# A change to a kernel

A Trainium2 kernel in Tile for eight cores. Each change is traced through the code before it is run; then its result is given, and at the end why.

## The inputs

From the reference program:

~~~python
D_MODEL = 1024
BATCH = 1
SEQ = 1024
DEPTH = 1
HEAD_DIM = 64
NA_HEADS = 8
NA_WIDTH = NA_HEADS * HEAD_DIM
NA_KR_MAX = 8
NA_KC = 16
GRID_W = 64
WG_HEADS = 8
WG_KV_HEADS = 2
WG_WIDTH = WG_HEADS * HEAD_DIM
WG_KV_WIDTH = WG_KV_HEADS * HEAD_DIM
WINDOW = 128
WG_BLOCK = 128
N_EXPERTS = 16
EC_CAPACITY_FACTOR = 2
D_FF = 2048
IN_SPLITS = (NA_WIDTH, NA_WIDTH, NA_WIDTH, WG_WIDTH, WG_KV_WIDTH, WG_KV_WIDTH, D_MODEL, D_MODEL)
IN_WIDTH = sum(IN_SPLITS)
LN_EPS = 1e-5
DN_ALPHA = (2 * DEPTH) ** 0.25
DN_BETA = (8 * DEPTH) ** -0.25
NEG_INF = -1e30
kernel_name = "hybrid_natten_wgqa_ecmoe_deepnorm"
_drawn_inputs = setup_float32
def setup_float32(seed: int = 0) -> dict:
    key = jax.random.key(0)
    ks = jax.random.split(key, 17)
    f = jnp.float32
    nrm = lambda k, shape, s: jax.random.normal(k, shape, f) * s
    L = DEPTH
    return {
        "x": nrm(ks[0], (BATCH, SEQ, D_MODEL), 1.0),
        "w_in": nrm(ks[1], (L, D_MODEL, IN_WIDTH), D_MODEL ** -0.5),
        "b_in": nrm(ks[2], (L, IN_WIDTH), 0.01),
        "rpb": nrm(ks[3], (L, NA_HEADS, 2 * NA_KR_MAX - 1, 2 * NA_KC - 1), 0.02),
        "sink": nrm(ks[4], (L, WG_HEADS), 0.5),
        "w_branch_a": nrm(ks[5], (L, NA_WIDTH, D_MODEL), DN_BETA * NA_WIDTH ** -0.5),
        "w_branch_b": nrm(ks[6], (L, WG_WIDTH, D_MODEL), DN_BETA * WG_WIDTH ** -0.5),
        "w_out": nrm(ks[7], (L, D_MODEL, D_MODEL), DN_BETA * D_MODEL ** -0.5),
        "ln1_g": 1.0 + nrm(ks[8], (L, D_MODEL), 0.02),
        "ln1_b": nrm(ks[9], (L, D_MODEL), 0.01),
        "w_router": nrm(ks[10], (L, D_MODEL, N_EXPERTS), D_MODEL ** -0.5),
        "w_gate": nrm(ks[11], (L, N_EXPERTS, D_MODEL, D_FF), D_MODEL ** -0.5),
        "w_up": nrm(ks[12], (L, N_EXPERTS, D_MODEL, D_FF), D_MODEL ** -0.5),
        "w_down": nrm(ks[13], (L, N_EXPERTS, D_FF, D_MODEL), DN_BETA * D_FF ** -0.5),
        "ln2_g": 1.0 + nrm(ks[14], (L, D_MODEL), 0.02),
        "ln2_b": nrm(ks[15], (L, D_MODEL), 0.01),
    }
def setup_float32(seed=0):
    import zlib
    import numpy as np
    out = dict(_drawn_inputs(seed))
    spreads = {}
    factors = {'b_in': 8.0,
     'rpb': 43.795,
     'sink': 8.0,
     'ln1_g': 2.751,
     'ln1_b': 5.488,
     'ln2_g': 8.262,
     'ln2_b': 16.474}
    for name, (base, spread) in spreads.items():
        noise = np.random.default_rng([zlib.crc32(name.encode()), seed]).standard_normal(out[name].shape)
        drawn = base * np.exp(spread * noise) if base else spread * noise
        out[name] = __import__('jax').numpy.asarray(drawn.astype(out[name].dtype))
    for name, factor in factors.items():
        out[name] = (out[name] * factor).astype(out[name].dtype)
    return out
def setup_inputs():
    return {k: jnp.asarray(v).astype(jnp.bfloat16) for k, v in setup_float32(0).items()}
~~~

## The kernel

This version passes the check below.

~~~python
import numpy as np
import ml_dtypes
from concourse import mybir
import concourse.bass as bass
from concourse.kernels.custom_comms import mesh
BF = mybir.dt.bfloat16
F32 = mybir.dt.float32
I32 = mybir.dt.int32
Op = mybir.AluOpType
Act = mybir.ActivationFunctionType
X = mybir.AxisListType.X
G8 = [list(range(8))]
NEG = -1e30
ALPHA = 2.0 ** 0.25
KS = [0, 8, 24, 32]
def input_shard_spec():
    A = ("core_a", "core_b", "hbm")
    return {
        "w_gate": (None, A, None, None),
        "w_up": (None, A, None, None),
        "w_down": (None, A, None, None),
    }
def _bf(a):
    return np.ascontiguousarray(a).astype(ml_dtypes.bfloat16)
def _na_masks():
    row = np.full((128, 2, 12), NEG, np.float32)
    col = np.full((128, 4, 32), NEG, np.float32)
    for rr in range(8):
        for cc in range(16):
            q = rr * 16 + cc
            for h in range(2):
                r = 8 * h + 7 - rr
                r0 = min(max(r - 4, 0), 8)
                kr = 4 * h + np.arange(12)
                row[q, h][(kr >= r0) & (kr < r0 + 8)] = 0.0
            for w in range(4):
                c = 16 * w + 15 - cc
                c0 = min(max(c - 8, 0), 48)
                kc = KS[w] + np.arange(32)
                col[q, w][(kc >= c0) & (kc < c0 + 16)] = 0.0
    return np.concatenate([row.reshape(128, 24), col.reshape(128, 128)], 1)
def _wg_bias():
    q = np.arange(128)[:, None]
    s = np.arange(384)[None] - 128
    d = np.abs(s - q).astype(np.float32)
    out = np.zeros((8, 128, 384), np.float32)
    for h in range(8):
        out[h] = np.where(d <= 128, -(2.0 ** -(h + 1)) * d, NEG)
    return out
def kernel(tc, ins, outs):
    nc = tc.nc
    out = outs[0]
    c_ident = nc.inline_tensor(_bf(np.eye(128)), name="c_ident")
    c_mask = nc.inline_tensor(_bf(_na_masks()), name="c_mask")
    c_wgb = nc.inline_tensor(_bf(_wg_bias()), name="c_wgb")
    c_iota = nc.inline_tensor(_bf(np.tile(np.arange(128.0)[None], (128, 1))), name="c_iota")
    tok = np.arange(128)[:, None, None] + 128 * np.arange(8)[None, :, None] + np.zeros((1, 1, 2))
    c_idx = nc.inline_tensor((1023 - tok).astype(np.int32).reshape(128, 16), name="c_idx")
    sel = (np.arange(48)[:, None] % 16 == np.arange(16)[None]).astype(np.float32)
    c_sel = nc.inline_tensor(_bf(sel), name="c_sel")
    rtab_d = nc.dram_tensor("rtab", (4736,), BF, kind="Internal")
    def open_pool(**kw):
        cm = tc.sbuf_pool(**kw)
        return cm, cm.__enter__()
    def close(cm):
        cm.__exit__(None, None, None)
    psum_cm = tc.psum_pool(name="ps", bufs=1)
    ps = psum_cm.__enter__()
    def mm_tile():
        return ps.tile([128, 512], F32, name="mm", tag="mm", bufs=4)
    def tr_tile(shape=(128, 1024), dt=BF, name="tr"):
        return ps.tile(list(shape), dt, name=name, tag="tr", bufs=2)
    def acc_tile(shape=(128, 512), dt=F32, name="acc", tag=None):
        acc_flip[0] ^= 1
        return ps.tile(list(shape), dt, name=name, tag=tag or ("accA", "accB")[acc_flip[0]], bufs=1)
    flip = [0]
    acc_flip = [0]
    def evac(o, i):
        flip[0] ^= 1
        if flip[0]:
            nc.vector.tensor_copy(o, i)
        else:
            nc.scalar.copy(o, i)
    fl = lambda a: a.rearrange("p a b -> p (a b)")
    sp_order = tc.manual_schedule(engines={mybir.EngineType.SP, mybir.EngineType.PE})
    sp_order.__enter__()
    cmP, P = open_pool(name="persist", bufs=1)
    cmR1, R1 = open_pool(name="ring1", bufs=1)
    cmB, B = open_pool(name="poolB", side="right", bufs=1)
    cmA, A = open_pool(name="poolA", bufs=1)
    pid = nc.sync.partition_id()
    gpid = nc.gpsimd.partition_id()
    xv = ins["x"][0].rearrange("(t p) d -> t p d", p=128)
    wv = ins["w_in"][0].rearrange("(k p) c -> p k c", p=128)
    bv = ins["b_in"][0].rearrange("(c o) -> c o", o=1)
    ident_t = P.tile([128, 128], BF, name="ident")
    ident = ident_t[:]
    zrow = A.tile([1, 512], BF, name="zrow")
    nc.gpsimd.memset(zrow[:], 0.0)
    nc.sync.dma_start(out=rtab_d[512:512 + 3720], in_=ins["rpb"][0].rearrange("h i j -> (h i j)"))
    nc.gpsimd.dma_start(out=rtab_d[0:512].rearrange("(o n) -> o n", o=1), in_=zrow[:])
    nc.gpsimd.dma_start(out=rtab_d[4232:4736].rearrange("(o n) -> o n", o=1), in_=zrow[:, 0:504])
    nc.scalar.dma_start(out=ident, in_=c_ident[:, :])
    warm = P.tile([1, 8], F32, name="warm")
    nc.vector.memset(warm[:], 0.0)
    nc.scalar.activation(warm[:, 0:4], warm[:, 4:8], Act.Exp)
    xs = [R1.tile([128, 1024], BF, name=f"x{t}", offset=16384 + 2048 * t) for t in range(8)]
    wqk = R1.tile([128, 8, 384], BF, name="wqk", offset=32768)
    wg = A.tile([128, 8, 256], BF, name="wg")
    bcol = A.tile([128, 3], F32, name="bcol")
    bgc = A.tile([128, 2], F32, name="bgc")
    kvh = pid // 4
    offs = [pid * 64, pid * 64 + 1536, pid * 64 + 512, kvh * 64 + 2048, pid * 64 + 1024, kvh * 64 + 2176]
    for t in (1, 3, 4, 6):
        nc.scalar.dma_start(out=xs[t][:], in_=xv[t])
    for t in (0, 2):
        nc.sync.dma_start(out=xs[t][:], in_=xv[t])
    for i, o in enumerate(offs):
        nc.sync.dma_start(out=wqk[:, :, i * 64:(i + 1) * 64], in_=wv[:, :, bass.ds(o, 64)])
    gsk = R1.tile([128, 1024], BF, name="gsk", offset=38912)
    skew = bass.AP(rtab_d, 512 - 140, [[465, 8], [31, 8], [1, 16], [1, 513]])
    for r in range(8):
        nc.sync.dma_start(out=gsk[r * 16:(r + 1) * 16, 0:513],
                          in_=skew[bass.ds(pid, 1), r].rearrange("o c m -> (o c) m"))
    for t in (5, 7):
        nc.sync.dma_start(out=xs[t][:], in_=xv[t])
    gkvh = gpid // 4
    goffs = [gpid * 64, gpid * 64 + 1536, gpid * 64 + 512, gkvh * 64 + 2048, gpid * 64 + 1024, gkvh * 64 + 2176]
    for i, o in enumerate(goffs):
        nc.gpsimd.dma_start(out=bcol[64 * (i % 2):64 * (i % 2) + 64, i // 2:i // 2 + 1], in_=bv[bass.ds(o, 64), :])
    for i in range(2):
        nc.gpsimd.dma_start(out=bgc[:, i:i + 1], in_=bv[bass.ds(gpid * 128 + 2304 + 1024 * i, 128), :])
    nmask = A.tile([128, 152], BF, name="nmask")
    nc.sync.dma_start(out=nmask[:], in_=c_mask[:, :])
    wgb = A.tile([128, 384], BF, name="wgb")
    nc.sync.dma_start(out=wgb[:], in_=c_wgb[bass.ds(pid, 1)].rearrange("o p k -> (o p) k"))
    skc = A.tile([128, 1], BF, name="skc")
    nc.sync.dma_start(out=skc[:], in_=ins["sink"][0:1, bass.ds(pid, 1)].broadcast_to([128, 1]))
    for i in range(2):
        nc.sync.dma_start(out=wg[:, :, i * 128:(i + 1) * 128], in_=wv[:, :, bass.ds(pid * 128 + 2304 + 1024 * i, 128)])
    xo = B.tile([128, 1024], BF, name="xo")
    nc.sync.dma_start(out=xo[:], in_=ins["x"][0, bass.ds(pid * 128, 128), :])
    wab = B.tile([128, 8, 1024], BF, name="wab")
    for k in range(0, 8, 4):
        nc.sync.dma_start(out=wab[0:64, k:k + 4], in_=ins["w_branch_a"][0].rearrange("(h p) d -> p h d", p=64)[:, k:k + 4])
        nc.sync.dma_start(out=wab[64:128, k:k + 4], in_=ins["w_branch_b"][0].rearrange("(h p) d -> p h d", p=64)[:, k:k + 4])
    wo = B.tile([128, 8, 1024], BF, name="wo")
    for k in range(0, 8, 2):
        nc.sync.dma_start(out=wo[:, k:k + 2, :], in_=ins["w_out"][0].rearrange("(k p) d -> p k d", p=128)[:, k:k + 2, :])
    gb = P.tile([128, 4, 1024], BF, name="gb")
    for i, n in enumerate(["ln1_g", "ln1_b", "ln2_g", "ln2_b"]):
        nc.sync.dma_start(out=gb[:, i, :], in_=ins[n][0:1, :].broadcast_to([128, 1024]))
    wr = B.tile([128, 8, 16], BF, name="wr")
    nc.sync.dma_start(out=wr[:], in_=ins["w_router"][0].rearrange("(k p) e -> p k e", p=128))
    iota = P.tile([128, 128], BF, name="iota")
    nc.sync.dma_start(out=iota[:], in_=c_iota[:, :])
    idx = P.tile([128, 16], I32, name="idx")
    nc.sync.dma_start(out=idx[:], in_=c_idx[:, :])
    sel48 = P.tile([48, 16], BF, name="sel48")
    nc.sync.dma_start(out=sel48[:], in_=c_sel[:, :])
    ones = P.tile([128, 128], BF, name="ones")
    nc.vector.memset(ones[:], 1.0)
    mhalfc = P.tile([128, 1], BF, name="mhalfc")
    nc.vector.memset(mhalfc[:], -0.5)
    mhalf = P.tile([128, 1], F32, name="mhalf")
    nc.vector.memset(mhalf[:], -0.5)
    pieces = []
    for e in range(2):
        for j in range(4):
            for n in ("w_gate", "w_up"):
                pieces.append((e, n, j, ins[n][0, e].rearrange("(k p) f -> p k f", p=128)[:, :, 512 * j:512 * (j + 1)]))
        for j in range(4):
            pieces.append((e, "w_down", j, ins["w_down"][0, e].rearrange("(c p) f -> p c f", p=128)[:, 4 * j:4 * (j + 1), :]))
    W = {}
    gate_n = [0]
    scr = P.tile([1, 64], BF, name="scr")
    def sp_wait(ap):
        g = gate_n[0]
        gate_n[0] += 1
        nc.sync.dma_start(out=scr[0:1, g:g + 1], in_=ap)
    last = []
    def load_piece(i, pool, tag):
        e, n, j, src = pieces[i]
        shp = [128, 8, 512] if n != "w_down" else [128, 4, 1024]
        if pool is R1:
            wt = pool.tile(shp, BF, name=f"w{i}", tag=tag, offset=8192 * int(tag[1:]))
        else:
            wt = pool.tile(shp, BF, name=f"w{i}", tag=tag)
        h = shp[1] // 2
        nc.sync.dma_start(out=wt[:, 0:h, :], in_=src[:, 0:h, :])
        nc.sync.dma_start(out=wt[:, h:, :], in_=src[:, h:, :])
        W[(e, n, j)] = wt
        last.append(wt)
        if len(last) > 1:
            sp_wait(last[-2][0:1, 0, 0:1])
    N1, N2 = 7, 7
    for i in range(2):
        load_piece(i, R1, f"s{i}")
    bna = A.tile([128, 8, 12, 32], BF, name="bna")
    g2 = A.tile([128, 2, 12, 48], BF, name="g2")
    ga = gsk[:]
    for h in range(2):
        i0 = 4 * (1 - h)
        nc.gpsimd.tensor_tensor(g2[:, h, :, 0:48], bass.AP(ga.tensor, ga.offset + 31 * i0, [list(ga.ap[0]), [31, 12], [1, 48]]),
                                nmask[:, 12 * h:12 * h + 12].unsqueeze(2).broadcast_to([128, 12, 48]), Op.add)
        for w in range(4):
            j0 = 16 + KS[w] - 16 * w
            eng = nc.gpsimd if w % 2 else nc.vector
            eng.tensor_tensor(bna[:, 4 * h + w], g2[:, h, :, j0:j0 + 32],
                              nmask[:, 24 + 32 * w:56 + 32 * w].unsqueeze(1).broadcast_to([128, 12, 32]), Op.add)
    bq8 = A.tile([128, 1], F32, name="bq8")
    nc.vector.tensor_scalar(bq8[:], bcol[:, 0:1], 0.125, None, Op.mult)
    nsk = A.tile([128, 1], F32, name="nsk")
    nc.vector.tensor_scalar(nsk[:], skc[:], -1.0, None, Op.mult)
    SW = [A.tile([128, 385], F32, name=f"sw{i}") for i in range(4)]
    for i in range(4):
        nc.vector.tensor_copy(SW[i][:, 0:1], nsk[:])
    xT = R1.tile([128, 8, 1024], BF, name="xT", offset=40960)
    kT_ = A.tile([128, 1024], BF, name="kT_")
    qwg = A.tile([128, 1024], BF, name="qwg")
    vwT = A.tile([128, 1024], BF, name="vwT")
    vnT = A.tile([64, 4, 16, 32], BF, name="vnT")
    qna = A.tile([64, 8, 8, 16], BF, name="qna")
    vwg = A.tile([128, 8, 64], BF, name="vwg")
    vna = A.tile([128, 4, 4, 64], BF, name="vna")
    def turn_x(t):
        pt = tr_tile()
        for k in range(8):
            nc.tensor.transpose(pt[:, k * 128:(k + 1) * 128], xs[t][:, k * 128:(k + 1) * 128], ident)
        o_, i_ = xT[:, :, t * 128:(t + 1) * 128], pt[:].rearrange("p (k c) -> p k c", k=8)
        if t in (1, 4, 6):
            nc.scalar.copy(o_, i_)
        else:
            nc.vector.tensor_copy(o_, i_)
    def project(hf, g):
        s = slice(hf * 512, (hf + 1) * 512)
        pm = mm_tile()[:]
        for k in range(8):
            nc.tensor.matmul(pm, wqk[:, k, g * 128:(g + 1) * 128], xT[:, k, s], start=(k == 0), stop=(k == 7))
        if g == 0:
            nc.vector.tensor_scalar(qna[:, hf * 4:hf * 4 + 4, ::-1, ::-1].rearrange("p w r c -> p r w c"),
                                    pm[0:64].rearrange("p (r w c) -> p r w c", r=8, w=4),
                                    bcol[0:64, 0:1], 0.125, Op.add, Op.mult)
            nc.scalar.activation(qwg[64:128, s], pm[64:128], Act.Identity, bias=bq8[64:128], scale=0.125)
        elif g == 1:
            nc.scalar.activation(kT_[:, s], pm, Act.Identity, bias=bcol[:, 1:2], scale=1.0)
        else:
            nc.vector.tensor_scalar(vwT[64:128, s], pm[64:128], bcol[64:128, 2:3], None, Op.add)
            pv_ = pm[0:64].rearrange("p (r c) -> p r c", c=64)
            for w in range(4):
                o_ = vnT[:, w, 8 * hf:8 * hf + 8, :]
                i_ = pv_[:, :, KS[w]:KS[w] + 32]
                if w % 2:
                    nc.scalar.activation(o_, i_, Act.Identity, bias=bcol[0:64, 2:3], scale=1.0)
                else:
                    nc.vector.tensor_scalar(o_, i_, bcol[0:64, 2:3], None, Op.add)
    for t in range(4):
        turn_x(t)
    for g in range(3):
        project(0, g)
        turn_x(4 + g)
    turn_x(7)
    for g in range(3):
        project(1, g)
    for i in range(2, 5):
        load_piece(i, R1, f"s{i}")
    for hf in range(2):
        pt = tr_tile()
        pt2 = tr_tile()
        for n in range(4):
            nc.tensor.transpose(pt[:, n * 64:(n + 1) * 64], vwT[64:128, (4 * hf + n) * 128:(4 * hf + n + 1) * 128],
                                ident[64:128, 64:128])
        for w in range(4):
            for g in range(2):
                c = 2 * w + g
                nc.tensor.transpose(pt2[:, c * 64:(c + 1) * 64],
                                    vnT[:, w, 8 * hf + 4 * g:8 * hf + 4 * g + 4, :].rearrange("p a b -> p (a b)"),
                                    ident[0:64, 0:64])
        nc.vector.tensor_copy(fl(vwg[:, 4 * hf:4 * hf + 4]), pt[:, 0:256])
        nc.scalar.copy(vna[:, :, 2 * hf:2 * hf + 2, :], pt2[:, 0:512].rearrange("p (w g d) -> p w g d", w=4, g=2))
    KTg = kT_[:].rearrange("p (r c) -> p r c", c=64)
    yT = A.tile([128, 1024], BF, name="yT")
    yTg = yT[:].rearrange("p (r c) -> p r c", c=64)
    th = [A.tile([128, 8, 128], BF, name=f"th{g}") for g in range(2)]
    thR = [B.tile([128, 8, 128], BF, name=f"thR{g}") for g in range(2)]
    bgh = A.tile([128, 2], F32, name="bgh")
    nc.vector.tensor_scalar(bgh[:], bgc[:], 0.5, None, Op.mult)
    def gate_part(g, hf, ks):
        if ks[0] == 0:
            gps[(g, hf)] = acc_tile(tag="accB")
        pm = gps[(g, hf)]
        for k in ks:
            nc.tensor.matmul(pm[:], wg[:, k, g * 128:(g + 1) * 128], xT[:, k, hf * 512:(hf + 1) * 512],
                             start=(k == 0), stop=(k == 7))
        if ks[-1] == 7:
            nc.scalar.activation(th[g][:, 4 * hf:4 * hf + 4, :], pm[:].rearrange("p (a b) -> p a b", a=4), Act.Tanh,
                                 bias=bgh[:, g:g + 1], scale=0.5)
    def gate_exchange(g):
        mesh.tile_mesh_alltoall_device(tc, thR[g][:], th[g][:], replica_groups=G8, stream="gates")
    gps = {}
    at = {}
    def keys(n):
        lo, hi = max(n - 1, 0), min(n + 1, 7)
        return lo, (hi - lo + 1) * 128
    def scores(n):
        h, w = n // 4, n % 4
        lo, nkey = keys(n)
        b0 = 128 if n == 0 else 0
        SN, S = mm_tile()[:, 0:384], mm_tile()[:, 0:nkey]
        nc.tensor.matmul(SN.rearrange("p (a b) -> p a b", b=32), qna[:, n].rearrange("p r c -> p (r c)"),
                         KTg[0:64, 4 * h:4 * h + 12, KS[w]:KS[w] + 32], start=True, stop=True)
        nc.tensor.matmul(S, qwg[64:128, n * 128:(n + 1) * 128], kT_[64:128, lo * 128:lo * 128 + nkey],
                         start=True, stop=True)
        SNx = A.tile([128, 384], F32, name="snx", tag="snx", bufs=4)
        for kind, sc, bias, Sx, nk, o in (
                ("N", SN, bna[:, n].rearrange("p a b -> p (a b)"), SNx, 384, 0),
                ("W", S, wgb[:, b0:b0 + nkey], SW[n % 4], nkey, 1)):
            negm = A.tile([128, 1], F32, name="negm", tag="negm", bufs=6)
            nc.vector.tensor_tensor_reduce(Sx[:, o:o + nk], sc, bias, -1.0, nsk[:] if o else 3.0e38, Op.add, Op.min, negm[:])
            pr = A.tile([128, 385], BF, name="pr", tag="pr", bufs=6)
            rs = A.tile([128, 1], F32, name="rs", tag="rs", bufs=6)
            nc.scalar.activation(pr[:, 0:o + nk], Sx[:, 0:o + nk], Act.Exp, bias=negm[:], scale=-1.0, accum_out=rs[:])
            ri = A.tile([128, 1], F32, name="ri", tag="ri", bufs=6)
            nc.vector.reciprocal(ri[:], rs[:])
            dg = A.tile([128, 128], BF, name="dg", tag="dg", bufs=6)
            (nc.vector if n == 7 else nc.gpsimd).tensor_scalar(dg[:], ident, ri[:], None, Op.mult)
            at[(n, kind)] = [pr, dg, nk, o]
    def turn(n):
        for kind in "NW":
            pr, dg, nk, o = at[(n, kind)]
            ptt = tr_tile((128, 512), F32)
            for j in range(nk // 128):
                nc.tensor.matmul(ptt[:, j * 128:(j + 1) * 128], pr[:, o + j * 128:o + (j + 1) * 128], dg[:],
                                 start=True, stop=True)
            pT = A.tile([128, 384], BF, name="pT", tag="pT", bufs=4)
            if kind == "N" or n % 4 == 3:
                nc.vector.tensor_copy(pT[:, 0:nk], ptt[:, 0:nk])
            else:
                nc.scalar.copy(pT[:, 0:nk], ptt[:, 0:nk])
            at[(n, kind)] = pT
    def values(n):
        h, w = n // 4, n % 4
        lo, nkey = keys(n)
        if w == 0:
            at["acc"] = acc_tile(tag="accA")
        acc = at["acc"]
        pN, pW = at[(n, "N")], at[(n, "W")]
        for j in range(3):
            nc.tensor.matmul(acc[0:64, w * 128:(w + 1) * 128], vna[:, w, h + j, :], pN[:, j * 128:(j + 1) * 128],
                             start=(j == 0), stop=(j == 2))
        for j in range(nkey // 128):
            nc.tensor.matmul(acc[64:128, w * 128:(w + 1) * 128], vwg[:, lo + j, :], pW[:, j * 128:(j + 1) * 128],
                             start=(j == 0), stop=(j == nkey // 128 - 1))
        if w == 3:
            for half in range(2):
                nc.vector.tensor_copy(
                    yTg[0:64, 8 * h:8 * h + 8, 32 * half:32 * half + 32].rearrange("p r (w c) -> p w r c", w=2),
                    acc[0:64, 256 * half:256 * half + 256].rearrange("p (w r c) -> p w r c", w=2, c=16)[:, :, ::-1, ::-1])
            nc.scalar.copy(yT[64:128, h * 512:(h + 1) * 512], acc[64:128, :])
    for n in range(10):
        if n < 8:
            scores(n)
        if n < 4:
            gate_part(0, n // 2, range(4 * (n % 2), 4 * (n % 2) + 4))
        if n == 3:
            gate_exchange(0)
        if n >= 2:
            values(n - 2)
        if 1 <= n <= 8:
            turn(n - 1)
    rec = B.tile([128, 8, 128], BF, name="rec")
    mesh.tile_mesh_alltoall_device(tc, rec[:], yT[:].rearrange("p (s f) -> p s f", s=8), replica_groups=G8)
    gate_part(1, 0, range(8))
    gate_part(1, 1, range(8))
    gate_exchange(1)
    close(cmA)
    cmR2, R2 = open_pool(name="ring2", bufs=1, reuse_waits="tile")
    sp_wait(rec[0:1, 0, 0:1])
    sp_wait(thR[1][0:1, 0, 0:1])
    for i in range(5, N1):
        load_piece(i, R1, f"s{i}")
    for i in range(N1, N1 + 2):
        load_piece(i, R2, f"s{i}")
    mixT = B.tile([128, 8, 128], BF, name="mixT")
    for c4 in range(2):
        pa, pb = mm_tile()[:], mm_tile()[:]
        for c in range(4):
            cc = c4 * 4 + c
            for h in range(8):
                nc.tensor.matmul(pa[:, c * 128:(c + 1) * 128], wab[0:64, h, cc * 128:(cc + 1) * 128], rec[0:64, h, :],
                                 start=(h == 0), stop=(h == 7))
                nc.tensor.matmul(pb[:, c * 128:(c + 1) * 128], wab[64:128, h, cc * 128:(cc + 1) * 128], rec[64:128, h, :],
                                 start=(h == 0), stop=(h == 7))
        ta = B.tile([128, 4, 128], BF, name="ta", tag="ta", bufs=2)
        tb = B.tile([128, 4, 128], BF, name="tb", tag="tb", bufs=2)
        v4 = lambda a: a.rearrange("p (a b) -> p a b", a=4)
        nc.vector.scalar_tensor_tensor(ta[:], thR[0][:, c4 * 4:c4 * 4 + 4, :], 1.0, v4(pa), Op.add, Op.mult)
        nc.vector.scalar_tensor_tensor(tb[:], thR[1][:, c4 * 4:c4 * 4 + 4, :], 1.0, v4(pb), Op.add, Op.mult)
        nc.vector.tensor_tensor(mixT[:, c4 * 4:c4 * 4 + 4, :], ta[:], tb[:], Op.add)
    res = B.tile([128, 1024], F32, name="res")
    st = B.tile([128, 4, 6], F32, name="st")
    pys = [acc_tile(), acc_tile(), tr_tile((128, 512), F32), tr_tile((128, 512), F32)]
    for k4 in range(2):
        for q in range(4):
            for k in range(4 * k4, 4 * k4 + 4):
                nc.tensor.matmul(pys[q][:, 0:256], mixT[:, k, :], wo[:, k, q * 256:(q + 1) * 256],
                                 start=(k == 0), stop=(k == 7))
    for q in range(4):
        s = slice(q * 256, (q + 1) * 256)
        nc.vector.scalar_tensor_tensor(res[:, s], xo[:, s], 2.0 * ALPHA, pys[q][:, 0:256], Op.mult, Op.add)
        nc.vector.bn_stats(st[:, q, :], res[:, s])
    def ln(pool, src, stats, eps, gi, dst, nm, done=None):
        mv = pool.tile([128, 2], F32, name=f"mv{nm}")
        nc.vector.bn_aggr(mv[:], stats)
        ve = pool.tile([128, 1], F32, name=f"ve{nm}")
        nc.vector.tensor_scalar(ve[:], mv[:, 1:2], eps, None, Op.add)
        rstd = pool.tile([128, 1], F32, name=f"rstd{nm}")
        nc.gpsimd.tensor_tensor(rstd[:], ve[:], mhalf[:], Op.pow)
        sl = [slice(0, 512), slice(512, 1024)]
        for s in sl:
            nc.vector.scalar_tensor_tensor(src[:, s], src[:, s], mv[:, 0:1], gb[:, gi, s], Op.subtract, Op.mult)
        for i, s in enumerate(sl):
            nc.vector.scalar_tensor_tensor(dst(i), src[:, s], rstd[:], gb[:, gi + 1, s], Op.mult, Op.add)
            if done:
                done(i)
    x1b = P.tile([128, 1024], BF, name="x1b")
    ln(B, res, fl(st[:]), 4e-5, 0, lambda i: x1b[:, 512 * i:512 * i + 512], "1")
    x1T = B.tile([128, 8, 128], BF, name="x1T")
    for k4 in range(2):
        pt = tr_tile()
        for k in range(4):
            nc.tensor.transpose(pt[:, k * 128:(k + 1) * 128], x1b[:, (4 * k4 + k) * 128:(4 * k4 + k + 1) * 128], ident)
        if k4:
            nc.scalar.copy(fl(x1T[:, 4:8]), pt[:, 0:512])
        else:
            nc.vector.tensor_copy(fl(x1T[:, 0:4]), pt[:, 0:512])
    pl = acc_tile()
    for k in range(8):
        nc.tensor.matmul(pl[:, 0:16], x1T[:, k, :], wr[:, k, :], start=(k == 0), stop=(k == 7))
    nm = B.tile([128, 1], F32, name="nm")
    nc.vector.tensor_reduce(nm[:], pl[:, 0:16], X, Op.max, negate=True)
    aff = B.tile([128, 16], F32, name="aff")
    rsum = B.tile([128, 1], F32, name="rsum")
    nc.scalar.activation(aff[:], pl[:, 0:16], Act.Exp, bias=nm[:], scale=1.0, accum_out=rsum[:])
    rinv = B.tile([128, 1], F32, name="rinv")
    nc.vector.reciprocal(rinv[:], rsum[:])
    nc.vector.tensor_scalar(aff[:], aff[:], rinv[:], None, Op.mult)
    af = P.tile([128, 8, 2], F32, name="af")
    mesh.tile_mesh_alltoall_device(tc, af[:], aff[:].rearrange("p (s f) -> p s f", s=8), replica_groups=G8)
    close(cmB)
    cmL, L = open_pool(name="late", side="right", bufs=1, reuse_waits="tile")
    xall = L.tile([128, 8, 1024], BF, name="xall")
    mesh.tile_mesh_allgather_device(tc, xall[:], x1b[:], "R p f -> S p R f", replica_groups=G8)
    sp_wait(xall[0:1, 0, 0:1])
    for i in range(N1 + 2, N1 + N2):
        load_piece(i, R2, f"s{i}")
    aff16 = af[:].rearrange("p a b -> p (a b)")
    key = P.tile([128, 16], F32, name="key")
    nc.vector.tensor_scalar(key[:], aff16, 1e-30, None, Op.add)
    ki = key[:].bitcast(I32)
    nc.vector.scalar_tensor_tensor(ki, ki, -1024, idx[:], Op.bitwise_and, Op.bitwise_or)
    def split3(src, nm):
        a3 = P.tile([128, 3, 16], BF, name=f"a3{nm}")
        r1 = P.tile([128, 16], F32, name=f"r1{nm}")
        nc.vector.tensor_copy(a3[:, 0, :], src)
        nc.vector.tensor_tensor(a3[:, 1, :], src, a3[:, 0, :], Op.subtract)
        nc.vector.tensor_tensor(r1[:], src, a3[:, 0, :], Op.subtract)
        nc.vector.tensor_tensor(a3[:, 2, :], r1[:], a3[:, 1, :], Op.subtract)
        return a3
    k3 = split3(key[:], "k")
    pt = tr_tile()
    nc.tensor.transpose(pt[0:48, 0:128], k3[:].rearrange("p a b -> p (a b)"), ident)
    kT = P.tile([48, 128], BF, name="kT")
    nc.vector.tensor_copy(kT[:], pt[0:48, 0:128])
    nkey = P.tile([128, 16], F32, name="nkey")
    nc.vector.tensor_scalar(nkey[:], key[:], -1.0, None, Op.mult)
    krow = L.tile([128, 2, 1024], F32, name="krow")
    ACT_T = (1, 3, 5)
    ORDER = (0, 1, 2, 3, 4, 5, 6, 7)
    radj = P.tile([128, 8], F32, name="radj")
    for t in range(8):
        nc.gpsimd.memset(radj[:, t:t + 1], 64.0 * len(ACT_T) - (0.5 if t in ACT_T else 0.0))
    oh = P.tile([128, 8, 2, 128], BF, name="oh")
    xinT = P.tile([128, 8, 2, 128], BF, name="xinT")
    gate = P.tile([128, 2], F32, name="gate")
    ghalf = P.tile([128, 2], F32, name="ghalf")
    ohT = P.tile([128, 8, 2, 128], BF, name="ohT")
    cs = {}
    def key_rows(e):
        pm = [mm_tile(), mm_tile()]
        for hf in range(2):
            for q in range(4):
                i = (hf * 4 + q) * 2 + e
                nc.tensor.matmul(pm[hf][:, q * 128:(q + 1) * 128], sel48[:, i:i + 1].broadcast_to([48, 128]), kT[:],
                                 start=True, stop=True)
        nc.vector.tensor_copy(krow[:, e, 0:512], pm[0][:])
        nc.scalar.copy(krow[:, e, 512:1024], pm[1][:])
    def compare(e):
        for t in ORDER:
            ct = L.tile([128, 1024], BF, name=f"c{e}_{t}", tag=f"c{t}")
            sc = slice(2 * t + e, 2 * t + e + 1)
            if t in ACT_T:
                nc.scalar.activation(ct[:], krow[:, e, :], Act.Sign, bias=nkey[:, sc], scale=1.0)
            else:
                nc.vector.tensor_scalar(ct[:], krow[:, e, :], key[:, sc], None, Op.is_lt)
            cs[(e, t)] = ct
    def rank_onehot(e):
        parts = [(0, 1, 2), (4, 3, 6), (5, 7)]
        prs = [acc_tile(), acc_tile(), mm_tile()]
        for pr, ts in zip(prs, parts):
            for j in range(8):
                for t in ts:
                    nc.tensor.matmul(pr[:, j:j + 1], cs[(e, t)][:, j * 128:(j + 1) * 128],
                                     mhalfc[:] if t in ACT_T else ones[:, 0:1], start=(t == ts[0]), stop=(t == ts[-1]))
        ra = P.tile([128, 8], F32, name=f"ra{e}")
        nc.vector.tensor_tensor(ra[:], prs[0][:, 0:8], radj[:], Op.add)
        nc.vector.tensor_tensor(ra[:], prs[1][:, 0:8], ra[:], Op.add)
        nc.vector.tensor_tensor(ra[:], prs[2][:, 0:8], ra[:], Op.add)
        for j in range(8):
            (nc.gpsimd if j >= 6 else nc.vector).tensor_scalar(oh[:, j, e, :], iota[:], ra[:, j:j + 1], None, Op.is_equal)
    def gather(e):
        for k4 in range(2):
            pm = mm_tile()
            for k in range(4):
                kk = k4 * 4 + k
                for j in range(8):
                    nc.tensor.matmul(pm[:, k * 128:(k + 1) * 128], xall[:, j, kk * 128:(kk + 1) * 128],
                                     oh[:, j, e, :], start=(j == 0), stop=(j == 7))
            evac(xinT[:, k4 * 4:k4 * 4 + 4, e, :], pm[:].rearrange("p (a b) -> p a b", a=4))
    def slots(e, g3):
        pg = acc_tile()
        for j in range(8):
            nc.tensor.matmul(pg[:, 0:3], oh[:, j, e, :], g3[:, :, 2 * j + e], start=(j == 0), stop=(j == 7))
        nc.vector.tensor_reduce(gate[:, e:e + 1], pg[:, 0:3], X, Op.add)
        pt = tr_tile()
        for j in range(8):
            nc.tensor.transpose(pt[:, j * 128:(j + 1) * 128], oh[:, j, e, :], ident)
        nc.vector.tensor_copy(ohT[:, :, e, :], pt[:].rearrange("p (a b) -> p a b", a=8))
    oe = P.tile([128, 2, 2, 512], BF, name="oe")
    hTs = [P.tile([128, 16, 128], BF, name=f"hT{e}") for e in range(2)]
    def gate_up(e, j):
        pgu = [mm_tile()[:], mm_tile()[:]]
        for i, n in enumerate(("w_gate", "w_up")):
            w_ = W[(e, n, j)]
            for c in range(4):
                for k in range(8):
                    nc.tensor.matmul(pgu[i][:, c * 128:(c + 1) * 128], w_[:, k, c * 128:(c + 1) * 128], xinT[:, k, e, :],
                                     start=(k == 0), stop=(k == 7))
        tg = P.tile([128, 512], BF, name="tg", tag="tg", bufs=2)
        nc.scalar.activation(tg[:], pgu[0], Act.Tanh, scale=0.5)
        sg = P.tile([128, 512], BF, name="sg", tag="sg", bufs=2)
        nc.vector.scalar_tensor_tensor(sg[:], tg[:], 1.0, pgu[0], Op.add, Op.mult)
        nc.vector.tensor_tensor(fl(hTs[e][:, 4 * j:4 * j + 4, :]), sg[:], pgu[1], Op.mult)
    ET = mybir.EngineType
    with tc.manual_schedule(engines={ET.DVE, ET.Activation}):
        key_rows(0)
        compare(0)
        key_rows(1)
        rank_onehot(0)
        compare(1)
        gather(0)
        gate_up(0, 0)
        rank_onehot(1)
        gate_up(0, 1)
        gather(1)
        g3 = split3(aff16, "g")
        slots(0, g3)
        slots(1, g3)
        nc.vector.tensor_scalar(ghalf[:], gate[:], 0.5, None, Op.mult)
    close(cmL)
    cmM, M = open_pool(name="moe", side="right", bufs=1, reuse_waits="tile")
    ohA = M.tile([128, 8, 2, 128], BF, name="ohA")
    mesh.tile_mesh_alltoall_device(tc, ohA[:].rearrange("p r e f -> p r (e f)"), ohT[:].rearrange("p r e f -> p r (e f)"),
                                   replica_groups=G8)
    for i in range(N1 + N2, 24):
        s = i % (N1 + N2)
        load_piece(i, R1 if s < N1 else R2, f"s{s}")
    oall = {}
    def down(e, hf):
        po = acc_tile()
        for c in range(16):
            nc.tensor.matmul(po[:], hTs[e][:, c, :], W[(e, "w_down", c // 4)][:, c % 4, hf * 512:(hf + 1) * 512],
                             start=(c == 0), stop=(c == 15))
        nc.scalar.activation(oe[:, e, hf, :], po[:], Act.Copy, scale=ghalf[:, e:e + 1])
        oall[(e, hf)] = M.tile([128, 8, 512], BF, name=f"oall{e}{hf}", tag=f"oall{e}{hf}")
        mesh.tile_mesh_allgather_device(tc, oall[(e, hf)][:], oe[:, e, hf, :], "R p f -> S p R f", replica_groups=G8)
    gate_up(0, 2)
    gate_up(0, 3)
    gate_up(1, 0)
    down(0, 0)
    down(0, 1)
    for j in range(1, 4):
        gate_up(1, j)
    pc = [None, None]
    for hf in range(2):
        pc[hf] = tr_tile((128, 512), F32)
        for r in range(8):
            nc.tensor.matmul(pc[hf][:], ohA[:, r, 0, :], oall[(0, hf)][:, r, :], start=(r == 0), stop=False)
    down(1, 0)
    down(1, 1)
    r2 = M.tile([128, 1024], F32, name="r2")
    st2 = M.tile([128, 2, 6], F32, name="st2")
    for hf in range(2):
        s = slice(hf * 512, (hf + 1) * 512)
        for r in range(8):
            nc.tensor.matmul(pc[hf][:], ohA[:, r, 1, :], oall[(1, hf)][:, r, :], start=False, stop=(r == 7))
        nc.vector.scalar_tensor_tensor(r2[:, s], x1b[:, s], ALPHA, pc[hf][:], Op.mult, Op.add)
        nc.vector.bn_stats(st2[:, hf, :], r2[:, s])
    ob = [M.tile([128, 512], BF, name=f"ob{i}") for i in range(2)]
    ov = out[0].rearrange("(r p) d -> p r d", p=128)
    def send(i):
        fin = M.tile([128, 8, 512], BF, name=f"fin{i}", tag=f"oall0{i}")
        mesh.tile_mesh_allgather_device(tc, fin[:], ob[i][:], "R p f -> S p R f", replica_groups=G8)
        nc.scalar.dma_start(out=ov[:, :, 512 * i:512 * i + 512], in_=fin[:])
    ln(M, r2, fl(st2[:]), 1e-5, 2, lambda i: ob[i][:], "2", send)
    sp_order.__exit__(None, None, None)
    for c in (cmM, cmR2, cmR1, cmP, psum_cm):
        close(c)
~~~

## The check

Each version is built for the chip and then run in the instruction-level simulator with its race detector on. The run must end, and the outputs must be finite and agree with the reference within bounds. A version can fail by a data race, a semaphore race, a deadlock, NaN or inf, wrong values, a read of memory that it has not written, or a refusal by the build. The simulator fills memory that was never written with NaN and refuses most reads of bytes that still belong to an earlier tile. Tile gives a tile its slot at its first write; tiles of one tag take their slots in the order in which the code first writes them, while other ready work may be reordered; a deadlock over slots is found when the kernel is built. The race detector takes semaphore waits and drains, with what follows from them, as order. Queue order serves between TensorE's matmuls and transposes, except in the row-tile case below; on another engine it does not order a compute instruction's write after an earlier compute instruction's read, whatever the distance. It also counts as data races, when nothing orders them, two engines on one PSUM bank and 32-partition quadrant, reads included; two matmuls from different row tiles of one tiling mode into one bank and quadrant; and two Pool instructions in which different Q7 cores both read or both write the same 16 partitions, the cores being counted from each operand's start partition. A wait on an engine's compute instruction covers its earlier compute instructions. Most reads of SBUF or PSUM bytes last written under another tensor's name are refused, padding included.

## Change 1, to the kernel above

~~~diff
--- before.py
+++ after.py
@@ -3,6 +3,8 @@
 from concourse import mybir
 import concourse.bass as bass
 from concourse.kernels.custom_comms import mesh
+from concourse.libnrt import PhysicalAddress
+from concourse.replica_groups import get_dma_mask_from_physical, logical_to_physical_core_id
 BF = mybir.dt.bfloat16
 F32 = mybir.dt.float32
 I32 = mybir.dt.int32
@@ -409,20 +411,18 @@
         s = slice(q * 256, (q + 1) * 256)
         nc.vector.scalar_tensor_tensor(res[:, s], xo[:, s], 2.0 * ALPHA, pys[q][:, 0:256], Op.mult, Op.add)
         nc.vector.bn_stats(st[:, q, :], res[:, s])
-    def ln(pool, src, stats, eps, gi, dst, nm, done=None):
+    def ln(pool, src, stats, eps, gi, dst, nm, cuts=((0, 512), (512, 512))):
         mv = pool.tile([128, 2], F32, name=f"mv{nm}")
         nc.vector.bn_aggr(mv[:], stats)
         ve = pool.tile([128, 1], F32, name=f"ve{nm}")
         nc.vector.tensor_scalar(ve[:], mv[:, 1:2], eps, None, Op.add)
         rstd = pool.tile([128, 1], F32, name=f"rstd{nm}")
         nc.gpsimd.tensor_tensor(rstd[:], ve[:], mhalf[:], Op.pow)
-        sl = [slice(0, 512), slice(512, 1024)]
+        sl = [slice(lo, lo + n) for lo, n in cuts]
         for s in sl:
             nc.vector.scalar_tensor_tensor(src[:, s], src[:, s], mv[:, 0:1], gb[:, gi, s], Op.subtract, Op.mult)
         for i, s in enumerate(sl):
             nc.vector.scalar_tensor_tensor(dst(i), src[:, s], rstd[:], gb[:, gi + 1, s], Op.mult, Op.add)
-            if done:
-                done(i)
     x1b = P.tile([128, 1024], BF, name="x1b")
     ln(B, res, fl(st[:]), 4e-5, 0, lambda i: x1b[:, 512 * i:512 * i + 512], "1")
     x1T = B.tile([128, 8, 128], BF, name="x1T")
@@ -536,7 +536,7 @@
         for j in range(8):
             nc.tensor.transpose(pt[:, j * 128:(j + 1) * 128], oh[:, j, e, :], ident)
         nc.vector.tensor_copy(ohT[:, :, e, :], pt[:].rearrange("p (a b) -> p a b", a=8))
-    oe = P.tile([128, 2, 2, 512], BF, name="oe")
+    oe = P.tile([128, 2, 1024], BF, name="oe")
     hTs = [P.tile([128, 16, 128], BF, name=f"hT{e}") for e in range(2)]
     def gate_up(e, j):
         pgu = [mm_tile()[:], mm_tile()[:]]
@@ -576,43 +576,66 @@
         s = i % (N1 + N2)
         load_piece(i, R1 if s < N1 else R2, f"s{s}")
     oall = {}
-    def down(e, hf):
+    def down(e, lo, n, drain):
         po = acc_tile()
         for c in range(16):
-            nc.tensor.matmul(po[:], hTs[e][:, c, :], W[(e, "w_down", c // 4)][:, c % 4, hf * 512:(hf + 1) * 512],
+            nc.tensor.matmul(po[:, 0:n], hTs[e][:, c, :], W[(e, "w_down", c // 4)][:, c % 4, lo:lo + n],
                              start=(c == 0), stop=(c == 15))
-        nc.scalar.activation(oe[:, e, hf, :], po[:], Act.Copy, scale=ghalf[:, e:e + 1])
-        oall[(e, hf)] = M.tile([128, 8, 512], BF, name=f"oall{e}{hf}", tag=f"oall{e}{hf}")
-        mesh.tile_mesh_allgather_device(tc, oall[(e, hf)][:], oe[:, e, hf, :], "R p f -> S p R f", replica_groups=G8)
+        o_ = oe[:, e, lo:lo + n]
+        if drain == "A":
+            nc.scalar.activation(o_, po[:, 0:n], Act.Copy, scale=ghalf[:, e:e + 1])
+        else:
+            nc.vector.tensor_scalar(o_, po[:, 0:n], ghalf[:, e:e + 1], None, Op.mult)
+        oall[(e, lo)] = M.tile([128, 8, n], BF, name=f"oall{e}_{lo}")
+        mesh.tile_mesh_allgather_device(tc, oall[(e, lo)][:], o_, "R p f -> S p R f", replica_groups=G8)
     gate_up(0, 2)
     gate_up(0, 3)
     gate_up(1, 0)
-    down(0, 0)
-    down(0, 1)
+    down(0, 0, 512, "A")
+    down(0, 512, 512, "A")
     for j in range(1, 4):
         gate_up(1, j)
-    pc = [None, None]
-    for hf in range(2):
-        pc[hf] = tr_tile((128, 512), F32)
+    parts = [(0, 512), (512, 256), (768, 256)]
+    pcs = []
+    for lo, n in parts:
+        pc = (tr_tile((128, 512), F32) if n == 512 else mm_tile())[:, 0:n]
+        o0 = oall[(0, lo - lo % 512)]
         for r in range(8):
-            nc.tensor.matmul(pc[hf][:], ohA[:, r, 0, :], oall[(0, hf)][:, r, :], start=(r == 0), stop=False)
-    down(1, 0)
-    down(1, 1)
+            nc.tensor.matmul(pc, ohA[:, r, 0, :], o0[:, r, lo % 512:lo % 512 + n], start=(r == 0), stop=False)
+        pcs.append(pc)
+    down(1, 0, 512, "A")
+    down(1, 512, 256, "V")
+    down(1, 768, 256, "A")
     r2 = M.tile([128, 1024], F32, name="r2")
-    st2 = M.tile([128, 2, 6], F32, name="st2")
-    for hf in range(2):
-        s = slice(hf * 512, (hf + 1) * 512)
+    st2 = M.tile([128, 4, 6], F32, name="st2")
+    for (lo, n), pc in zip(parts, pcs):
+        s = slice(lo, lo + n)
         for r in range(8):
-            nc.tensor.matmul(pc[hf][:], ohA[:, r, 1, :], oall[(1, hf)][:, r, :], start=False, stop=(r == 7))
-        nc.vector.scalar_tensor_tensor(r2[:, s], x1b[:, s], ALPHA, pc[hf][:], Op.mult, Op.add)
-        nc.vector.bn_stats(st2[:, hf, :], r2[:, s])
-    ob = [M.tile([128, 512], BF, name=f"ob{i}") for i in range(2)]
+            nc.tensor.matmul(pc, ohA[:, r, 1, :], oall[(1, lo)][:, r, :], start=False, stop=(r == 7))
+        nc.vector.scalar_tensor_tensor(r2[:, s], x1b[:, s], ALPHA, pc, Op.mult, Op.add)
+        for c in range(lo, lo + n, 256):
+            nc.vector.bn_stats(st2[:, c // 256, :], r2[:, c:c + 256])
+    cuts = [(0, 256), (256, 768)]
+    ob = [M.tile([128, n], BF, name=f"ob{lo}") for lo, n in cuts]
+    fin = [M.tile([128, 8, n], BF, name=f"fin{lo}") for lo, n in cuts]
+    for f in fin:
+        nc.gpsimd.memset(f[:], 0.0)
+    ln(M, r2, fl(st2[:]), 1e-5, 2, lambda i: ob[i][:], "2", cuts=cuts)
     ov = out[0].rearrange("(r p) d -> p r d", p=128)
-    def send(i):
-        fin = M.tile([128, 8, 512], BF, name=f"fin{i}", tag=f"oall0{i}")
-        mesh.tile_mesh_allgather_device(tc, fin[:], ob[i][:], "R p f -> S p R f", replica_groups=G8)
-        nc.scalar.dma_start(out=ov[:, :, 512 * i:512 * i + 512], in_=fin[:])
-    ln(M, r2, fl(st2[:]), 1e-5, 2, lambda i: ob[i][:], "2", send)
+    with tc.collective(replica_groups=G8, shared_outs=[f[:] for f in fin], sems=2, stream="fin") as cc:
+        for arm in tc.SwitchCoreId([mybir.EngineType.Pool]):
+            rank = arm.logical % 8
+            phys = [logical_to_physical_core_id(arm.logical - rank + r, arm.node_id_4) for r in range(8)]
+            masks = [get_dma_mask_from_physical(p, phys[0]) for p in phys]
+            to = PhysicalAddress.from_phys(phys[0], node_id=arm.node_id_4)
+            for i in range(2):
+                cc.remote_dma(fin[i][:, rank, :], ob[i][:], remote_sem=cc.sems[i], pid=to.pnc, routing_id=to.rid,
+                              dma_engine_mask=masks[rank])
+            if rank == 0:
+                for i in range(2):
+                    cc.wait_inc(cc.sems[i], sum(bin(m).count("1") for m in masks), acquire=[fin[i][:]])
+    for i, (lo, n) in enumerate(cuts):
+        nc.scalar.dma_start(out=ov[:, :, lo:lo + n], in_=fin[i][:])
     sp_order.__exit__(None, None, None)
     for c in (cmM, cmR2, cmR1, cmP, psum_cm):
         close(c)
~~~

### Trace

1. The diff, hunk by hunk.
 - Imports: `PhysicalAddress`, `get_dma_mask_from_physical`, `logical_to_physical_core_id`.
 - `ln`: `done` goes and `cuts` arrives, with default halves `((0, 512), (512, 512))`.
 - `oe`: shape `[128, 2, 2, 512]` becomes `[128, 2, 1024]`, in pool P.
 - `down(e, lo, n, drain)`: matmul width `n`, PSUM drained by ScalarE or VectorE, gathers into `oall{e}_{lo}`.
 - Combine: three accumulators, one in `tr` and two in `mm`; `st2` grows to `[128, 4, 6]`.
 - End: `ob` is cut 256/768; two `fin` tiles have their own tags and are memset; `tc.collective` with two semaphores sends to rank 0 only; output DMAs follow.

2. `ln`. The first call keeps the default, so `sl` is 0:512 and 512:1024, and `dst(i)` writes `x1b[:, 512*i:512*i+512]`, as before. In the second call `cuts = [(0, 256), (256, 768)]` gives 0:256 and 256:1024, with destinations `ob0` of 256 and `ob256` of 768. Widths match. `mv`, `ve`, `rstd` are written before use under the names they are read by. Closed.

3. `down`. The calls are (0,0,512), (0,512,512), (1,0,512), (1,512,256), (1,768,256). For the last, `W[(1,"w_down",c//4)][:, c%4, 768:1024]` stays inside 1024 columns, and `po[:, 0:256]` is one bank. The 16 trips set `start` at c=0 and `stop` at c=15. The "V" drain is `nc.vector.tensor_scalar(o_, po[:, 0:n], ghalf[:, e:e + 1], None, Op.mult)`: one PSUM tensor input, an SBUF pointer scalar, an SBUF bf16 output. VectorE may read PSUM. `ghalf` was written before `close(cmL)`. Closed.

4. `oe` alternates `accA`/`accB` sources and takes disjoint column ranges. The bytes are 2·1024·2 = 4096, the same as 2·2·512·2. No growth in P.

5. Combine. For lo=0: `oall[(0, 0)]`, columns 0:512. For lo=512: 512 − 0 = 512, columns 0:256. For lo=768: 768 − 256 = 512, columns 256:512. All three keys exist. For e=1 the keys 0, 512 and 768 have widths 512, 256 and 256. Closed.

6. Do the open groups share a bank? PSUM tags are `mm` 4, `tr` 2, `accA` 1, `accB` 1, which is 8 banks. `pcs` holds one `tr` bank and two `mm` banks. `start=(r == 0)` occurs once per bank and the e=1 pass uses `start=False`, so no group clears another's bits. All `gate_up` calls precede `pcs`, and nothing later asks for `mm`; the later `down` calls use only `accA`/`accB`. No slot cycle there.

7. `bn_stats`: part 0 runs c=0 and 256 into rows 0 and 1; part 1 runs c=512 into row 2; part 2 runs c=768 into row 3. Four equal counts of 256 feed `bn_aggr` through `fl(st2[:])`. `res` uses the same form. Closed.

8. Final transfer. Each arm sends `ob[i]` into `fin[i][:, rank, :]` on `phys[0]`, and only rank 0 waits, for the sum of the bits of all eight masks. Each sender uses `masks[rank]`, so the expected count covers each sender once per semaphore, rank 0 included. `i=0` and `i=1` have separate semaphores. Can a peer's write meet rank 0's memset? `shared_outs` names both `fin` tiles; the collective's ready handshake is inside lines not printed, so nothing is concluded against it. Ranks 1 to 7 write zeros to their own `out`; whether those copies are compared is not printed.

9. Space. Before, `fin` used `tag=f"oall0{i}"` and cost nothing. Now it costs 8·256·2 = 4096 plus 8·768·2 = 12288, so M grows by 16384 bytes. Does it fit? Live at that time are P, R1, R2 and M, since `close(cmA)`, `close(cmB)` and `close(cmL)` have run.
 - R1: `s0`..`s6`, 7·8192 = 57344; `xT` at 40960 also ends at 57344.
 - R2: `s7`..`s13`, 57344.
 - P, large: `gb` 8192, `x1b` 2048, `oh` 4096, `xinT` 4096, `ohT` 4096, `oe` 4096, `hT0`/`hT1` 8192, `tg` 2·1024, `sg` 2·1024 = 38912.
 - P, 256-byte tiles: `ident`, `iota`, `ones`, `kT` = 1024, giving 39936.
 - P, small, padded to 32 bytes: `warm` 32, `idx` 64, `sel48` 32, `mhalfc` 32, `mhalf` 32, `scr` 128, `af` 64, `key` 64, `a3k` 96, `r1k` 64, `a3g` 96, `r1g` 64, `nkey` 64, `radj` 32, `gate` 32, `ghalf` 32, `ra0`/`ra1` 64 = 992. P is 40928.
 - M: `ohA` 4096; `oall` 8192+8192+8192+4096+4096 = 32768; `fin` 16384; `r2` 4096; `ob` 512+1536 = 2048; `st2` 96; `mv2`, `ve2`, `rstd2` 96. M is 59584.
 Total: 40928 + 57344 + 57344 + 59584 = 215200.

10. The limit. The Trainium skill's SBUF page gives 224 KiB active per partition less 16 KiB of DMA-descriptor scratch, about 208 KiB: 229376 − 16384 = 212992. The total is 2208 bytes over. Leaving out every small tile (992 + 192), 214016 is still 1024 over.

11. Does the same account contradict the passing code? Old M was 4096 + 32768 + 4096 + 2048 + about 160 = 43168, and the old total 198784: it fits.
 The tightest earlier point is P + R1 + A + B. A comes to about 58752: `wg` 4096, `bna` 6144, `SW` 4·1568, `snx` 4·1536, `pr` 6·800, `th` 4096, `vnT` 4096 and the rest. B comes to about 53856: `wab` and `wo` 32768, `thR` 4096, `ta`/`tb` 4096, `res` 4096 and the rest. That totals about 210880.
 P + R1 + R2 + B is about 209472. Both lie under 212992, so the account agrees with a passing build.

12. Can anything save the 2208 bytes? `fin0` and `fin256` have names and no shared tag, and M has `bufs=1`. `oall0_0` and `oall0_512` no longer lend their slots, since `fin` no longer names a tag of theirs. P stays open until the last loop, as do both rings. In M each distinct tag keeps its own slot for the pool's lifetime, so early ends of use do not help.

13. Weighing. The index, bank and width changes close. The private `fin` tiles take the right-hand pool past the space that P and the two rings leave: 212992 − 155616 = 57376 available against 59584 wanted. This is met at the build, before any wait or value counts. What remains uncertain is the exact usable limit, given as approximate, and the unprinted collective. The forecast is a refusal for lack of SBUF space.

Verdict before the run: the build refuses it (chance of passing: 24 in 100).

### Result

The version was refused by the build.

~~~text
ValueError: Not enough space for pool "moe" with 58.1875 kb per partition, max_allocated=0 in MemoryType.SB. There was 55.875 kb per partition left
Pool allocated at kernel.py:78
~~~

## Trying a fix

Step 9 found it: its 59584 bytes for M are the message's 58.1875 kb, against 55.875 kb (57216) left, so 2368 bytes are missing. The private `fin` tiles set it off. `r2`, 4096 bytes and local, can take the spent slot of `oall0_0`, leaving the transfer's targets alone.

~~~diff
--- before.py
+++ after.py
@@ -587,5 +587,5 @@
         else:
             nc.vector.tensor_scalar(o_, po[:, 0:n], ghalf[:, e:e + 1], None, Op.mult)
-        oall[(e, lo)] = M.tile([128, 8, n], BF, name=f"oall{e}_{lo}")
+        oall[(e, lo)] = M.tile([128, 8, n], BF, name=f"oall{e}_{lo}", tag=f"oall{e}_{lo}")
         mesh.tile_mesh_allgather_device(tc, oall[(e, lo)][:], o_, "R p f -> S p R f", replica_groups=G8)
     gate_up(0, 2)
@@ -607,5 +607,5 @@
     down(1, 512, 256, "V")
     down(1, 768, 256, "A")
-    r2 = M.tile([128, 1024], F32, name="r2")
+    r2 = M.tile([128, 1024], F32, name="r2", tag="oall0_0")
     st2 = M.tile([128, 4, 6], F32, name="st2")
     for (lo, n), pc in zip(parts, pcs):
~~~

M falls by 4096 bytes to 55488, or 54.1875 kb, under 55.875 kb. `r2` is first written after the expert-1 matmuls of part 0, which follow the last reads of `oall0_0` on TensorE and need nothing from `r2`, so no slot cycle arises. The risk left is what the refusal hid: the announced counts of the final collective, its handshake with the memsets, and the zeros that ranks 1 to 7 write out. Chance of passing: 77 in 100.

The patched version passed the check.

The pass confirms the shortage and that `r2` can live in the spent slot of `oall0_0`. It also bears out the two-semaphore transfer that the forecast left open, in the simulator, as the patched version was not run on a chip. The patch cures the fault and gives up no part of the change: the reads that `r2` waits for already precede its matmuls on TensorE. The explicit tag on `oall` was not tested alone, so its need is unproven.

## Why change 1 failed

The rule that decides is Tile's: without `offset=`, each tag of a pool keeps its own slots, and only tiles of one tag share them. The check on the total is the build's. Before the change, `tag=f"oall0{i}"` put each `fin` on the slot of a spent `oall` tile of 8192 bytes, so the receive buffers added nothing and M stood at 43168 bytes.

On a chip. The build refuses this version, so no program exists and nothing reaches a chip.

The trace in hindsight. The forecast of a refusal was right, and step 9 decided it; step 12 rightly explained why no slot was shared.

Step 13 is false in "57376 available": the message leaves 57216, so the "2208 bytes over" of step 10 falls 160 short of the real excess. The printed tiles of P do sum to 40928, so those 160 bytes cannot be attributed from the printed code. Step 9's "M grows by 16384 bytes" counts `fin` alone: padded to 32 bytes, `st2` also goes from 64 to 96, so M grows by 16416.

Step 8 rested on lines left out, and the refusal settled nothing about them. The patched version keeps that collective as it stood, with both semaphores and rank 0 as the only receiver, and passes the check.

To carry over. When an edit gives a tile its own name in place of a tag that shared a spent slot, add up that pool in bytes against what the pools still open leave, and allow some slack for bytes the printed tiles do not show.
